# A change to a kernel

A Trainium2 kernel in raw Bass. Each change is traced through the code before it is run; then its result is given, and at the end why.

## The inputs

From the reference program:

~~~python
D_MODEL = 1024
BATCH = 1
SEQ = 2048
DEPTH = 1
HEAD_DIM = 64
MIX_WIDTH = D_MODEL
FOX_HEADS = (MIX_WIDTH // 2) // HEAD_DIM
SWA_Q_HEADS = (MIX_WIDTH // 2) // HEAD_DIM
SWA_KV_HEADS = 2
SWA_GROUP = SWA_Q_HEADS // SWA_KV_HEADS
WINDOW = 128
Q_BLOCK = 128
ROPE_THETA = 10000.0
RMS_EPS = 1e-6
FOX_W = FOX_HEADS * HEAD_DIM
SWA_W = SWA_Q_HEADS * HEAD_DIM
SWA_KV_W = SWA_KV_HEADS * HEAD_DIM
IN_SIZES = (FOX_W, FOX_W, FOX_W, FOX_HEADS, FOX_W, SWA_W, SWA_KV_W, SWA_KV_W, SWA_W)
IN_WIDTH = FOX_W * 4 + FOX_HEADS + SWA_W * 2 + SWA_KV_W * 2
N_META = 16
MIX_WIDTH_2 = D_MODEL
ATTN_WIDTH = MIX_WIDTH_2 // 2
HGRN_WIDTH = MIX_WIDTH_2 - ATTN_WIDTH
ATTN_HEADS = 8
ATTN_HEAD_DIM = ATTN_WIDTH // ATTN_HEADS
KV_RANK = 128
IDX_HEADS = 4
IDX_DIM = 64
TOPK_MAX = 256
HGRN_EXPAND = 128
HGRN_HEADS = HGRN_WIDTH // HGRN_EXPAND
HGRN_CHUNK = 64
REL_BUCKETS = 32
REL_MAX_DIST = 128
DN_ALPHA = (2 * DEPTH) ** 0.25
DN_BETA = (8 * DEPTH) ** -0.25
EPS = 1e-6
def setup_inputs(seed=0):
    out = dict(first_inputs(seed))
    for name, value in second_inputs(seed + 1).items():
        if name != "x":
            out[name + "_2"] = value
    return out
def setup_inputs(seed=0):
    import zlib
    import numpy as np
    out = dict(_drawn_inputs(seed))
    spreads = {}
    factors = {'sinks': 8.0,
     'meta_tokens_2': 6.66,
     'rel_bias_2': 8.0,
     'kv_norm_g_2': 8.0,
     'hgrn_norm_g_2': 2.851,
     'ln_b_2': 2.676}
    for name, (base, spread) in spreads.items():
        noise = np.random.default_rng([zlib.crc32(name.encode()), seed]).standard_normal(out[name].shape)
        drawn = base * np.exp(spread * noise) if base else spread * noise
        out[name] = __import__('jax').numpy.asarray(drawn.astype(out[name].dtype))
    for name, factor in factors.items():
        out[name] = (out[name] * factor).astype(out[name].dtype)
    return out
~~~

## The kernel

This version passes the check below. Parts that the changes do not touch are left out, as marked.

~~~python
import numpy as np
from contextlib import ExitStack
import concourse.bass as bass
from concourse import mybir
F32 = mybir.dt.float32
F32R = mybir.dt.float32r
BF16 = mybir.dt.bfloat16
I32 = mybir.dt.int32
ALU = mybir.AluOpType
ACT = mybir.ActivationFunctionType
AX = mybir.AxisListType
ds = bass.ds
P = 128
S = 2048
# ... lines 15 to 21 left out
class Tally:
    def __init__(self, eng, sem):
        self.eng, self.sem, self.at, self.lap, self.base = eng, sem, 0, 0, 0
    def up(self, ins):
        ins.then_inc(self.sem, 1)
        self.at += 1
        return ins
    def settle(self):
        self.eng.wait_ge(self.sem, self.lap + self.at)
    def enter(self, i, per):
        self.base, self.per, self.lap = self.at, per, i * per
# ... lines 33 to 43 left out
    def sem(self, name):
        self.used.append(self.nc.alloc_semaphore(name=name))
        return self.used[-1]
# ... lines 47 to 52 left out
def stage_modulate(nc, used, x, c, c_act, w_ada, b_ada, g_pre, hT, positions, inv_freq, turns, first_weights):
# ... lines 54 to 60 left out
    with ExitStack() as own:
# ... lines 62 to 66 left out
        ident, ones = m.sb("identA", [P, P]), m.sb("onesA", [P, 1])
# ... lines 68 to 88 left out
        s_const = m.sem("a_constants_made")
# ... lines 90 to 126 left out
        def _(gp):
# ... lines 128 to 131 left out
            gp.affine_select(out=ident[:], in_=ident[:], compare_op=ALU.not_equal, fill=1.0, base=0,
                             pattern=[[-1, P]], channel_multiplier=1).then_inc(s_const, 1)
# ... lines 134 to 183 left out
        def _(v):
# ... lines 185 to 226 left out
            v.sem_inc(s_ang, 1)
            add_weights(4)
            add_weights(5)
            v.wait_ge(s_const, 1)
# ... lines 231 to 271 left out
        def _(pe):
            pe.wait_ge(s_vec, 48)
            pe.wait_ge(s_const, 1)
            pe.matmul(pvec[:, 0:4 * DC], lhsT=vectors[:], rhs=ident[0:4 * DC, 0:4 * DC], start=True, stop=True).then_inc(s_flat, 1)
# ... lines 276 to 300 left out
        self.before = before
# ... lines 302 to 311 left out
def stage_project(nc, used, tag, hT, w, jobs, forget=None, first_weights=None, gate=None, ahead=None, stored=None):
# ... lines 313 to 316 left out
    with ExitStack() as own:
# ... lines 318 to 322 left out
        if any(j.pieces is not None for j in jobs):
# ... lines 324 to 328 left out
        if forget is not None:
            f_src, b_fgate, cum2 = forget
            tri, ones, ident = (m.sb(tag + x, [P, P]) for x in ("tri", "ones", "ident"))
# ... lines 332 to 445 left out
        def _(gp):
            def split(job, n, pl):
# ... lines 448 to 457 left out
                gp.sem_inc(s_tick, 1)
# ... lines 459 to 462 left out
            def constants():
# ... lines 464 to 471 left out
                own_.up(gp.affine_select(out=ident[:], in_=ident[:], compare_op=ALU.not_equal, fill=1.0, base=0,
                                         pattern=[[-1, P]], channel_multiplier=1))
                own_.up(gp.affine_select(out=tri[:], in_=ones[:], compare_op=ALU.is_ge, fill=0.0, base=0,
                                         pattern=[[1, P]], channel_multiplier=-1))
                own_.settle()
                gp.sem_inc(s_tri, 1)
            sweep(gp, split, ((1, constants),))
        @block.tensor
        def _(pe):
# ... lines 481 to 501 left out
            def turn_cum():
                pe.wait_ge(s_cum, 1)
                pe.transpose(pC[:, 2], f_hi[:].bitcast(F32), ident[:])
                pe.transpose(pC[:, 3], f_lo[:], ident[:]).then_inc(s_turn, 1)
# ... lines 506 to 557 left out
        def _(v):
# ... lines 559 to 581 left out
            def run_forget():
# ... lines 583 to 597 left out
                v.sem_inc(s_cum, 1)
# ... lines 599 to 627 left out
HD = 64
H = 8
def make_masks(gp, own_, ident, mask_diag=None, mask_prev=None):
    own_.up(gp.memset(ident, 0.0))
    own_.settle()
    own_.up(gp.affine_select(out=ident, in_=ident, compare_op=ALU.not_equal, fill=1.0, base=0,
                             pattern=[[-1, P]], channel_multiplier=1))
    for mk, op_base in ((mask_diag, 0), (mask_prev, 1)):
# ... lines 636 to 639 left out
        if op_base == 0:
            own_.up(gp.affine_select(out=mk, in_=mk, compare_op=ALU.is_ge, fill=NEG, base=0,
                                     pattern=[[-1, P]], channel_multiplier=1))
        else:
            own_.up(gp.affine_select(out=mk, in_=mk, compare_op=ALU.is_gt, fill=NEG, base=0,
                                     pattern=[[1, P]], channel_multiplier=-1))
# ... lines 646 to 667 left out
    n_ = lambda s: tag + s
# ... lines 669 to 821 left out
        own_ = Tally(v, s_dve)
# ... lines 823 to 882 left out
def stage_turn(nc, used, rows, meta, blocks, hT_meta, HT, stored, ahead):
    NB = 4
    with ExitStack() as own:
        m = Memory(nc, own, used)
        ident = m.sb("identT", [P, P])
# ... lines 888 to 894 left out
        s_m, s_const, s_gp = m.sem("t_meta_loaded"), m.sem("t_identity"), m.sem("t_pool_own")
# ... lines 896 to 912 left out
        def _(gp):
# ... lines 914 to 916 left out
            gp.affine_select(out=ident[:], in_=ident[:], compare_op=ALU.not_equal, fill=1.0, base=0,
                             pattern=[[-1, P]], channel_multiplier=1).then_inc(s_const, 1)
        @block.tensor
        def _(pe):
            pe.wait_ge(s_const, 1)
# ... lines 922 to 982 left out
def stage_recur(nc, used, QH, FH, FHm, IV, IVm, first, norm_g, RR, lift, room, next_queries):
# ... lines 984 to 1009 left out
    for step, h in seq:
        if step in range(NL + 1) or step == "norm":
            order[step, h] = grid
            grid += 1
        elif step in ("values", "turn", "update", "out"):
# ... lines 1015 to 1049 left out
    with ExitStack() as own:
# ... lines 1051 to 1068 left out
        ident = m.sb("identG", [P, P])
# ... lines 1070 to 1086 left out
        s_ident, s_zero, s_const, s_gp, s_dve = (m.sem("g_" + n) for n in ("identity", "products_blank", "constants", "pool_own", "dve_own"))
# ... lines 1088 to 1116 left out
        def _(sp):
# ... lines 1118 to 1149 left out
            def store_lifted(k, what, n):
# ... lines 1151 to 1153 left out
                elif what in ("high", "low"):
# ... lines 1155 to 1158 left out
                elif what == "values":
# ... lines 1160 to 1162 left out
            for step, h in seq:
# ... lines 1164 to 1169 left out
                if (step, h) == ("turn", GH - 1):
                    sp.wait_ge(s_mv, GH)
                    for half in (slice(0, HD), slice(HD, P)):
# ... lines 1173 to 1186 left out
        def _(gp):
            own_ = Tally(gp, s_gp)
            own_.up(gp.memset(ident[:], 0.0))
# ... lines 1190 to 1192 left out
            own_.up(gp.affine_select(out=ident[:], in_=ident[:], compare_op=ALU.not_equal, fill=1.0, base=0,
                                     pattern=[[-1, P]], channel_multiplier=1))
            own_.settle()
            own_.up(gp.tensor_copy(sel[:, 0, :], ident[:]))
            own_.settle()
            gp.sem_inc(s_ident, 1)
            own_.up(gp.memset(ones[:], 1.0))
            own_.up(gp.tensor_scalar(minus[:], ident[:], -1.0, None, ALU.mult))
            own_.settle()
            gp.sem_inc(s_zero, 1)
            for l in range(1, 5):
# ... lines 1204 to 1208 left out
                own_.up(gp.affine_select(out=view, in_=view, compare_op=ALU.is_ge, fill=0.0, base=0,
                                         pattern=[[-2 * w, nb], [0, 2 * w]], channel_multiplier=1))
                own_.settle()
                own_.up(gp.affine_select(out=view, in_=view, compare_op=ALU.is_gt, fill=0.0, base=w,
                                         pattern=[[2 * w, nb], [0, 2 * w]], channel_multiplier=-1))
# ... lines 1214 to 1216 left out
                gp.sem_inc(s_const, 1)
# ... lines 1218 to 1232 left out
        def _(act):
# ... lines 1234 to 1240 left out
            def take_lifted(k, what, n):
# ... lines 1242 to 1246 left out
                elif what == "turn_uk":
                    act.activation(uk[:].rearrange("p j d -> p (j d)"), pL[:], ACT.Copy).then_inc(s_lx, 1)
                    act.wait_ge(s_const, 4)
# ... lines 1250 to 1252 left out
                elif what == "squares":
# ... lines 1254 to 1261 left out
                elif what == "values":
# ... lines 1263 to 1279 left out
            for step, h in seq:
# ... lines 1281 to 1291 left out
                elif step == "prepare":
# ... lines 1293 to 1296 left out
                elif step == "values":
# ... lines 1298 to 1303 left out
                elif step == "turn":
# ... lines 1305 to 1310 left out
                elif step == "out":
# ... lines 1312 to 1323 left out
                elif step == "norm":
# ... lines 1325 to 1334 left out
                elif step in range(1, NL + 1) and WIDE[step - 1] > MERGED:
# ... lines 1336 to 1345 left out
                elif step not in ("prepare", "keys", "queries"):
# ... lines 1347 to 1349 left out
        def _(v):
# ... lines 1351 to 1361 left out
            def level(l, h):
                b, u = h % 2, order[l, h]
                w = WIDE[l - 1]
                if l == 0 or w <= MERGED:
                    if l == 0 and h < 2:
                        v.wait_ge(s_zero, 1)
                    if l and h == 0:
                        v.wait_ge(s_const, l)
                    for g in range(NG):
                        v.wait_ge(s_lv[g], u + 1)
                        to = AT[b][:, columns(g)].rearrange("p (c t) -> p c t", t=P)
                        if l == 0:
                            last = v.tensor_tensor(to, pG[:, g], ident[:].unsqueeze(1).to_broadcast([P, 4, P]), ALU.mult)
# ... lines 1375 to 1388 left out
            for at, (step, h) in enumerate(seq):
# ... lines 1390 to 1400 left out
                elif (step, h) == ("prepare", 0):
# ... lines 1402 to 1412 left out
                elif step == "prepare":
# ... lines 1414 to 1417 left out
                elif step == "keys" and h:
# ... lines 1419 to 1422 left out
                elif step == "queries":
# ... lines 1424 to 1429 left out
                elif step == "update":
# ... lines 1431 to 1449 left out
                elif step == "norm":
# ... lines 1451 to 1458 left out
        def _(pe):
            def beside(step, h, spot):
# ... lines 1461 to 1467 left out
                elif what == "turn_uk":
                    for j in range(4):
                        last = pe.transpose(pL[:, j * P:(j + 1) * P], uk[:, j, :], ident[:])
                elif what == "squares":
# ... lines 1472 to 1474 left out
                elif what == "high":
# ... lines 1476 to 1478 left out
                elif what == "low":
# ... lines 1480 to 1500 left out
            for step, h in seq:
                b = h % 2
                if step in range(NL + 1):
# ... lines 1504 to 1507 left out
                    elif step == 0:
                        pass
                    elif step == 1:
# ... lines 1511 to 1526 left out
                elif step == "values":
                    pe.wait_ge(s_vl, 32 * rank("values", h) + 32)
                    products(step, h, lambda k, t, c: pe.transpose(pX[:, k, c, :], VT[:, tile(t)], ident[:]))
# ... lines 1530 to 1532 left out
                    pe.transpose(pM[0:NMETA, P:2 * P], VT[:, S:E], ident[:]).then_inc(s_mv, 1)
                elif step == "turn":
                    pe.wait_ge(s_kup, level_rank(NL, h) + 1)
                    products(step, h, lambda k, t, c: pe.transpose(pX[:, k, c, :], KS[b][:, tile(t)], ident[:]))
                    pe.wait_ge(s_mkc, rank(step, h))
                    pe.wait_ge(s_mvc, 2 * (h // 2) + 2)
                    pe.transpose(pM[0:NMETA, 0:P], KS[b][:, S:E], ident[:]).then_inc(s_mk, 1)
                elif step == "update":
# ... lines 1541 to 1548 left out
                elif step == "out":
# ... lines 1550 to 1560 left out
                elif step == "norm":
# ... lines 1562 to 1571 left out
QB4 = 512
NJ = S // QB4
class Head:
    def __init__(self, z, g, v, q=None, k=None, raw=None, cum=None, sink=None):
        self.z, self.g, self.v, self.q, self.k = z, g, v, q, k
        self.raw, self.cum, self.sink = raw, cum, sink
        self.local = raw is not None
class Sweep:
    def __init__(self, heads, meta):
        self.heads, self.meta = heads, meta
        self.units, self.chunks, self.blocks = [], [], []
        self.unit0, self.chunk0, self.chunk_of = [], [], []
        self.head_unit0, self.head_chunk0, self.head_block0 = [], [], []
        for h in range(len(heads)):
# ... lines 1586 to 1588 left out
            for j in range(NJ):
                self.unit0.append(len(self.units))
                self.chunk0.append(len(self.chunks))
# ... lines 1592 to 1599 left out
        self.chunk0.append(len(self.chunks))
        self.head_unit0.append(len(self.units))
        self.lead = max(len(self.tiles(h, NJ - 1)) for h in range(len(heads))) + 5
# ... lines 1603 to 1613 left out
        for B, unit in enumerate(self.unit0[:-1]):
            last = done[self.chunk0[B + 1] - 1]
# ... lines 1616 to 1620 left out
    def parts(self, h, i):
        return 1 if self.heads[h].local else -(-self.seen(i) // QB4)
    def tiles(self, h, j):
        if self.heads[h].local:
            return range(max(0, 4 * j - 1), 4 * j + 4)
        return range(-(-self.seen(4 * j + 3) // P))
    def columns(self, h, j, kt):
        if self.heads[h].local:
            return max(0, kt - 4 * j) * P, min(QB4, (kt - 4 * j + 2) * P)
        return max(0, kt * P - self.meta - j * QB4), QB4
# ... lines 1631 to 1634 left out
def mask_tile_col(j, kt):
    return max(0, kt * P - NMETA - j * QB4) // P * P
MASK_TILES = [(j, kt) for j in range(NJ) for kt in range(4 * j + 5)]
MASK_WIDTHS = [QB4 - mask_tile_col(j, kt) for j, kt in MASK_TILES]
# ... lines 1639 to 1643 left out
def stage_attend(nc, used, tag, heads, NB, lent, ahead, late=(), rel=None, turns=None, sinks=None, follow=None):
    meta = 0 if rel is None else NMETA
    sw = Sweep(heads, meta)
    NH, NK, U, NBL = len(heads), meta + S, len(sw.units), len(sw.blocks)
    NKT = -(-NK // P)
    PVLAG, TAIL, SR, PR = (2, 10, 3, 3) if rel is None else (3, 11, 3, 4)
    HALF, GATES, OUTS = QB4 // 2, 4, 4 if rel is None else 2
    local_no = {h: n for n, h in enumerate(h for h in range(NH) if heads[h].local)}
    plain_no = {h: sum(1 for g in range(h) if g % NB == h % NB and not heads[g].local)
                for h in range(NH) if not heads[h].local}
    sink_no = {B: n for n, B in enumerate(B for B in range(NBL) if heads[sw.blocks[B][0]].local)}
    sink_block = {n: B for B, n in sink_no.items()}
    with ExitStack() as own:
        m = Memory(nc, own, used)
        n_ = lambda s: tag + s
        ident = m.sb(n_("ident"), [P, P])
        identb = m.sb(n_("identb"), [P, P], BF16)
        ident_r = m.sb(n_("identr"), [P, P], F32R)
        QA, QL = ([m.sb(n_(f"{x}{b}"), [P, S], F32R) for b in range(NB)] for x in ("QA", "QL"))
        KA, KL = ([m.sb(n_(f"{x}{b}"), [P, NK], F32R) for b in range(NB)] for x in ("KA", "KL"))
        vv = m.sb(n_("vv"), [P, NB, NKT, P])
        PT = m.sb(n_("PT"), [P, PR, QB4])
        mxc = m.sb(n_("mxc"), [P, 2, 4, NJ + 1])
        Mx = m.sb(n_("Mx"), [P, 4 if rel is None else 1, P], F32R)
        Mx_columns = Mx[:, :, 96] if rel is None else Mx[:, 0].rearrange("p (r c) -> p r c", r=4)[:, :, 0]
        zz = m.sb(n_("zz"), [P, GATES, QB4])
        w, oz = (m.sb(n_(x), [P, 2, HALF]) for x in ("w", "oz"))
        G = m.sb(n_("G"), [P, OUTS, HALF])
        if rel is None:
            maskf = m.sb(n_("maskf"), [P, 2, 2, P])
            mask = m.sb(n_("mask"), [P, 2, 2, P], BF16)
            last_mask = m.sb(n_("lastmask"), [P, QB4], BF16)
            junk = maskf[:].rearrange("p z a b -> p (z a b)").bitcast(BF16).rearrange("p (z k) -> p z k", z=2)
        else:
# ... lines 1678 to 1680 left out
            junk = m.sb(n_("junk"), [P, 2, QB4], BF16)
            biasf = m.sb(n_("biasf"), [P, 2, 2, BAND])
            bias = m.sb(n_("bias"), [P, 2, 3, BAND], F32R)
        if local_no:
            cosT, sinT, rqs, rks = (lent[:, 2 * z:2 * z + 2].rearrange("p a b -> p (a b)") for z in range(4))
            rq, rk = (m.sb(n_(x), [P, S]) for x in ("rq", "rk"))
            snk, snk8 = m.sb(n_("snk"), [P, H]), m.sb(n_("snk8"), [P, H])
            es = m.sb(n_("es"), [P, 2, QB4])
            only = m.sb(n_("only"), [P, P])
        pM = m.ps(n_("pM"), [P, 2, QB4])
# ... lines 1691 to 1697 stand in the diff
        s_hi = [m.sem(n_(f"high_parts_loaded{b}")) for b in range(NB)]
        s_lo = [m.sem(n_(f"low_parts_loaded{b}")) for b in range(NB)]
        s_cum = [m.sem(n_(f"cum_loaded{b}")) for b in range(NB)]
        s_v = [m.sem(n_(f"values_loaded{b}")) for b in range(NB)]
        s_z = [m.sem(n_(f"gates_loaded{b}")) for b in range(GATES)]
# ... lines 1703 to 1716 left out
        if local_no:
            s_tab, s_rk = m.sem(n_("turn_tables_loaded")), m.sem(n_("raw_keys_loaded"))
            s_snk = m.sem(n_("sinks_loaded"))
            s_es = m.sem(n_("sink_exponentials"))
        lower, upper = slice(0, HD), slice(HD, P)
# ... lines 1722 to 1731 left out
        def chunk_keys(h, j, r, c):
            i = 4 * j + r
            if heads[h].local:
                return max(0, i - 1) * P, (i + 1) * P
            return c * QB4, min((c + 1) * QB4, sw.seen(i))
        def near(i, c, wd):
            first = i * P - BACK
            a, b = max(first, c * QB4, 0), min(first + BAND, c * QB4 + wd)
            return (a - c * QB4, a - first, b - a) if b > a else None
        def near_turned(j, kt):
            first = kt * P - NMETA
            a, b = max(first, j * QB4), min(first + BAND, (j + 1) * QB4)
            return (a - j * QB4, a - first, b - a) if b > a else None
        if follow is not None:
            def pieces(b):
                return [t[b][:, z * D:(z + 1) * D] for t in (QA, QL, KA, KL) for z in range(2)]
# ... lines 1748 to 1752 left out
            programs = follow(m, OutPlace(
                pieces(gone), pieces(going), parts[0:2], parts[2:4], rq[:].rearrange("p (b k t) -> p b k t", b=2, k=DC),
                rk[:].rearrange("p (b d) -> p b d", b=2), zz[:].rearrange("p (b a) k -> p b (a k)", b=2),
                es[:].rearrange("p a b -> p (a b)"),
# ... lines 1757 to 1759 left out
        def _(sp):
            def load_head(h):
                b, hd = h % NB, heads[h]
# ... lines 1763 to 1772 left out
                if not hd.local:
                    if rel is None:
                        sp.dma_start(QA[b][lower].bitcast(F32), hd.q[0]).then_inc(s_hi[b], 16)
                    sp.dma_start(KA[b][lower].bitcast(F32), hd.k[0]).then_inc(s_hi[b], 16)
                if hd.cum is not None:
                    if h < NB:
                        sp.wait_ge(s_blank[b], 1)
                    sp.dma_start(KA[b][HD:HD + 2, :].bitcast(F32), hd.cum).then_inc(s_cum[b], 16)
# ... lines 1781 to 1789 left out
            def load_values(h):
# ... lines 1791 to 1793 left out
                if meta:
                    sp.dma_start(vv[0:NMETA, b, NT, 0:HD], heads[h].v[NT * P:E]).then_inc(s_v[b], 16)
                sp.dma_start(vv[:, b, 0:NT, 0:HD], heads[h].v[0:NT * P].rearrange("(t p) d -> p t d", p=P)
# ... lines 1797 to 1802 left out
            def store(B):
                h, j = sw.blocks[B]
                sp.wait_ge(s_norm, B + 1)
                for z, half in enumerate((lower, upper)):
                    at = j * QB4 + z * HALF
                    sp.dma_start(heads[h].g[:, at:at + HALF], G[half, B % OUTS]).then_inc(s_st[B % OUTS], 16)
# ... lines 1809 to 1812 left out
            def load_turned_masks(j):
                tiles = list(sw.tiles(0, j))
                first, last = MASK_AT[j, 0], MASK_AT[j, tiles[-1]]
                nk, end = sw.keys(j, tiles[-1]), last + QB4 - mask_tile_col(j, tiles[-1])
                sp.dma_start(mkt[:, first:last], MKT[:, first:last]).then_inc(s_mt[j], 16)
                sp.dma_start(mkt[0:nk, last:end], MKT[0:nk, last:end]).then_inc(s_mt[j], 16)
            if local_no:
                sp.dma_start(snk[:], sinks.to_broadcast([P, H])).then_inc(s_snk, 16)
# ... lines 1821 to 1832 left out
            for h in range(1, NB):
                load_head(h)
                load_values(h)
                if local_no and h == 1:
# ... lines 1837 to 1840 left out
            for B in range(NBL):
# ... lines 1842 to 1848 left out
                if (h, j) == ((NH - 1, 0) if follow is None else (NH - 3, 2)):
                    sp.wait_ge(s_part, 2 * (NH - 1 if rel is not None else len(local_no)))
# ... lines 1851 to 1860 left out
                return
            for b in range(OUTS):
                sp.wait_ge(s_st[b], 32 * (NBL // OUTS))
        @block.gpsimd
        def _(gp):
            own_ = Tally(gp, s_gp)
# ... lines 1867 to 1891 stand in the diff
            def ones_beside_values(b):
                step(gp.memset(vv[:, b, :, HD:P], 1.0))
                gp.sem_inc(s_ones[b], 1)
            def blank(b):
                step(gp.memset(KA[b][HD:P, :].bitcast(F32), 0.0))
                step(gp.memset(KA[b][96:97, :].bitcast(F32), -1.0))
                gp.sem_inc(s_blank[b], 1)
                step(gp.memset(QA[b][HD:P, :].bitcast(F32), 0.0))
                if heads[0].cum is not None:
                    step(gp.memset(QA[b][HD:HD + 2, :].bitcast(F32), 1.0))
                gp.sem_inc(s_blank[b], 1)
# ... lines 1903 to 1911 left out
            PIECES = [slice(at, at + QB4) for at in range(0, S, QB4)]
# ... lines 1913 to 1920 left out
            def load_raw(h):
                q, k = heads[h].raw
                for dst, src, sem in ((rk, k, s_rk), (rq, q, s_rq)):
                    if src is not None:
                        for z in range(4):
                            row = HD // 2 * (z % 2)
                            gp.dma_start(dst[z * 32:z * 32 + 32, :], src[row:row + 32]).then_inc(sem, 16)
                for dst, src, sem in ((rks, k, s_rk), (rqs, q, s_rq)):
                    if src is not None:
                        for z in range(4):
                            row = HD // 2 * (1 - z % 2)
                            gp.dma_start(dst[z * 32:z * 32 + 32, :], src[row:row + 32]).then_inc(sem, 16)
            def split_local(h):
                n, b = local_no[h], h % NB
                if n == 0:
                    gp.wait_ge(s_tab, 128)
                if heads[h].raw[1] is not None:
# ... lines 1938 to 1943 left out
                else:
                    gp.wait_ge(s_blank[b], 2)
                for at in PIECES:
                    own_.up(gp.tensor_copy(QA[b][lower, at], rq[lower, at]))
                    own_.up(gp.tensor_copy(KA[b][lower, at], rk[lower, at]))
                own_.settle()
                gp.sem_inc(s_part, 1)
# ... lines 1951 to 1956 left out
                for at in PIECES:
                    own_.up(gp.tensor_tensor(QL[b][lower, at], rq[lower, at], QA[b][lower, at].bitcast(F32), ALU.subtract))
# ... lines 1959 to 1962 left out
                gp.sem_inc(s_part, 1)
            def split_queries(h):
# ... lines 1965 to 1968 left out
                for at in PIECES:
                    own_.up(gp.tensor_copy(QA[b][lower, at], rq[lower, at]))
                own_.settle()
                gp.sem_inc(s_part, 1)
                for at in PIECES:
                    own_.up(gp.tensor_copy(QL[b][upper, at], rq[upper, at]))
                for at in PIECES:
                    own_.up(gp.tensor_tensor(QL[b][lower, at], rq[lower, at], QA[b][lower, at].bitcast(F32), ALU.subtract))
                own_.settle()
                gp.sem_inc(s_part, 1)
# ... lines 1979 to 1984 stand in the diff
            if locals_:
                gp.wait_ge(s_lo[0], 64)
                load_raw(locals_[0])
            for h in range(NH if rel is not None else 0):
                split_bias(h)
# ... lines 1990 to 2003 left out
        def _(pe):
            def max_scores(n):
                h, j, r, c = sw.chunks[n]
                b, i, hd = h % NB, 4 * j + r, heads[h]
                k0, k1 = chunk_keys(h, j, r, c)
                wd = k1 - k0
                if n == sw.head_chunk0[h]:
                    if hd.local:
                        pe.wait_ge(s_part, 2 * local_no[h] + 1)
                    elif rel is None:
                        pe.wait_ge(s_hi[b], 32 * plain_no[h] + 32)
                    else:
                        if h >= 1:
                            pe.wait_ge(s_part, 2 * h - 1)
                        pe.wait_ge(s_hi[b], 16 * plain_no[h] + 16)
# ... lines 2019 to 2031 stand in the diff
                last = pe.matmul(bank, lhsT=QA[b][0:96, i * P:(i + 1) * P], rhs=KA[b][0:96, k0:k1],
                                 start=True, stop=True)
                if rel is not None and near(i, c, wd):
                    to, frm, k = near(i, c, wd)
                    last = pe.matmul(pM[:, n % 2, to:to + k], lhsT=ident_r[:], rhs=bias[:, b, 0, frm:frm + k],
                                     start=False, stop=True, skip_group_check=True)
# ... lines 2038 to 2043 stand in the diff
                    last = pe.matmul(pR[:, r], lhsT=Mx[:, r], rhs=ident_r[:], start=True, stop=True)
                last.then_inc(s_tr, 1)
            def scores(u):
                h, j, kt = sw.units[u]
                hd, b, B, k = heads[h], h % NB, h * NJ + j, u % SR
# ... lines 2049 to 2054 stand in the diff
                    if j == 0:
                        if hd.local:
                            pe.wait_ge(s_part, 2 * local_no[h] + 2)
                        elif rel is None:
                            pe.wait_ge(s_lo[b], 64 * plain_no[h] + 64)
                        else:
# ... lines 2061 to 2067 left out
                keys, queries = slice(kt * P, kt * P + nk), slice(j * QB4 + c0, j * QB4 + c1)
                bank = pS[0:nk, k, c0:c1]
                pe.matmul(bank, lhsT=KA[b][:, keys], rhs=QA[b][:, queries], start=True, stop=False)
                last = pe.matmul(bank, lhsT=KL[b][:, keys], rhs=QL[b][:, queries], start=False, stop=True)
                if hd.local:
                    a = P if kt == 4 * j - 1 else 0
                    near_mask = mask[:, 1].rearrange("p a b -> p (a b)")[:, a:a + c1 - c0]
                    last = pe.matmul(bank, lhsT=identb[:], rhs=near_mask, start=False, stop=True, skip_group_check=True)
                elif rel is None and kt >= 4 * j:
                    last = pe.matmul(pS[:, k, c0:c0 + P], lhsT=identb[:], rhs=mask[:, 1, 0], start=False, stop=True,
                                     skip_group_check=True)
                if rel is not None:
                    if near_turned(j, kt):
                        to, frm, wd = near_turned(j, kt)
                        for z in (1, 2):
                            last = pe.matmul(pS[0:nk, k, to:to + wd], lhsT=ident_r[:, 0:nk], rhs=bias[:, b, z, frm:frm + wd],
                                      start=False, stop=True, skip_group_check=True)
                last.then_inc(s_sc, 1)
            def values(u):
# ... lines 2087 to 2095 left out
                        pe.wait_ge(s_v[b], (32 if meta else 16) * (h // NB + 1))
                if heads[h].local and u == sw.unit0[B]:
                    n = sink_no[B]
                    pe.wait_ge(s_es, n + 1)
                    pe.matmul(pO[:, B % 2], lhsT=only[:], rhs=es[:, n % 2], start=True, stop=True)
                pe.wait_ge(s_ex if rel is None else s_masked, u + 1)
# ... lines 2102 to 2108 stand in the diff
                for n in chunks_at(u):
                    max_scores(n)
                if 0 <= u < U:
                    scores(u)
                if 0 <= u - PVLAG < U:
                    values(u - PVLAG)
# ... lines 2115 to 2117 left out
        def _(act):
# ... lines 2119 to 2126 left out
            def max_rows(B):
                h, j = sw.blocks[B]
                act.wait_ge(s_tr, B + 1)
                if rel is None:
                    last = act.activation(QA[h % NB][96:P, j * QB4:(j + 1) * QB4], pR[96:P].rearrange("p a b -> p (a b)"),
                                          ACT.Copy)
                else:
                    for r in range(4):
                        at = j * QB4 + r * P
                        last = act.activation(QA[h % NB][96:97, at:at + P], pR[32 * r:32 * r + 1, 0], ACT.Copy)
                last.then_inc(s_mr, 1)
            def load_gate(B):
# ... lines 2139 to 2142 left out
                for half in (lower, upper):
                    act.dma_start(zz[half, B % GATES], heads[h].z[:, j * QB4:(j + 1) * QB4]).then_inc(s_z[B % GATES], 16)
            def gate(B):
                h, j = sw.blocks[B]
                act.wait_ge(s_z[B % GATES], 32 * (B // GATES) + 32)
                act.activation(zz[upper, B % GATES], zz[upper, B % GATES], ACT.Exp, scale=-1.0).then_inc(s_ez, 1)
            def sink(B):
                h, j = sw.blocks[B]
                if heads[h].local:
# ... lines 2152 to 2157 stand in the diff
            if rel is not None:
                for j in range(NJ):
                    at = slice(j * QB4, (j + 1) * QB4)
                    act.activation(QA[0][lower, at], rq[lower, at], ACT.Copy).then_inc(s_fh, 1)
                for j in range(NJ):
                    at = slice(j * QB4, (j + 1) * QB4)
# ... lines 2164 to 2166 left out
            act.wait_ge(s_const, 1)
# ... lines 2168 to 2184 left out
        def _(v):
            own_ = Tally(v, s_dve)
            def take_max(n):
# ... lines 2188 to 2192 left out
                if rel is not None:
                    at = OFF[i] + i * NMETA + c * QB4
                    seen = chosen[:, at:at + wd]
                elif heads[h].local:
                    seen = mask[:, 0].rearrange("p a b -> p (a b)")[:, 2 * P - wd:2 * P]
                elif c == sw.parts(h, i) - 1:
                    seen = last_mask[:, QB4 - wd:QB4]
# ... lines 2200 to 2213 left out
                p = PT[0:nk, u % PR, c0:c1]
                v.scalar_tensor_tensor(p, p, CAP, mkt[0:nk, at + c0:at + c1], ALU.min, ALU.mult).then_inc(s_masked, 1)
            def max_columns(B):
                h, j = sw.blocks[B]
                v.wait_ge(s_mx, sw.chunk0[B + 1])
# ... lines 2219 to 2225 stand in the diff
                    v.sem_inc(s_stat, 1)
                    return
                runs = [(r, sw.parts(h, 4 * j + r)) for r in range(4)]
                for n in sorted(set(p for _, p in runs)):
                    a, b = min(r for r, p in runs if p == n), max(r for r, p in runs if p == n) + 1
# ... lines 2231 to 2247 left out
            def finish(B):
                v.wait_ge(s_oz, B + 1)
                if B >= OUTS:
                    v.wait_ge(s_st[B % OUTS], 32 * (B // OUTS))
                own_.settle()
# ... lines 2253 to 2276 stand in the diff
                    masked(u - 1)
                for n in chunks_at(u):
                    h, j = sw.chunks[n][0:2]
                    if rel is not None and h == 0 and n == sw.chunk0[j]:
                        v.wait_ge(s_mk[j], 64)
                    take_max(n)
                    if n + 1 in sw.chunk0:
                        max_columns(sw.chunk0.index(n + 1) - 1)
# ... lines 2285 to 2299 left out
def stage_choose(nc, used, blocks, hT_meta, HT, w, strips, QI, KW, MK, MKT, first_weights, next_head):
    CH = 512
    FREE = TOPK // P
    NQ = NT - FREE
# ... lines 2304 to 2312 left out
    for n, (z, s) in enumerate(tiles):
        if n in (NS - 2, NS):
            products += [(n, 2 * z), (n + 1, 2 * z), (n, 2 * z + 1), (n + 1, 2 * z + 1)]
        elif n not in (NS - 1, NS + 1):
# ... lines 2317 to 2345 left out
    def runs(i, kt0):
        j, out = i // 4, []
        for z, kt in enumerate(group(i, kt0)):
            at = MASK_AT[j, kt] + i % 4 * P - mask_tile_col(j, kt)
            if out and keys_of(i, kt) == P and at - out[-1][1] == out[-1][2] * QB4:
# ... lines 2351 to 2357 left out
    with ExitStack() as own:
# ... lines 2359 to 2362 left out
        ident, causal = m.sb("identI", [P, P]), m.sb("causalI", [P, P])
        identb = m.sb("identbI", [P, P], BF16)
# ... lines 2365 to 2367 left out
        found, key, cand, low, mask = (m.sb(n + "I", [P, NQ], I32) for n in ("found", "key", "cand", "low", "msk"))
        ones, bits = m.sb("onesbI", [P, NQ], I32), m.sb("bitsI", [P, BITS], I32)
        T, count, want, bump, quota = (m.sb(n + "I", [P, NQ]) for n in ("T", "count", "want", "bump", "quota"))
# ... lines 2371 to 2383 left out
        s_first = m.sem("c_first_weights_high")
# ... lines 2385 to 2390 left out
        s_in, s_const, s_gp, s_dve, s_act = (m.sem("i_" + n) for n in (
# ... lines 2392 to 2409 left out
        def wait_mask(eng, i):
            if i < FREE:
                eng.wait_ge(s_const, 1)
# ... lines 2413 to 2467 left out
        def _(gp):
            own_ = Tally(gp, s_gp)
            make_masks(gp, own_, ident[:], causal[:])
            for ins in (gp.tensor_copy(identb[:], ident[:]), gp.memset(mk_free[:], 0.0)):
# ... lines 2472 to 2480 left out
            gp.sem_inc(s_const, 1)
# ... lines 2482 to 2516 left out
            gp.sem_inc(s_bits, 1)
# ... lines 2518 to 2525 left out
        def _(pe):
# ... lines 2527 to 2555 left out
            def turn_mask(n):
# ... lines 2557 to 2560 left out
                for kt in group(i, kt0):
                    rows = keys_of(i, kt)
                    last = pe.matmul(pS[0:rows, n % 4 // 2, n % 2, (kt - kt0) * P:(kt - kt0 + 1) * P],
                                     lhsT=mk(i)[:, kt * P:kt * P + rows], rhs=identb[:], start=True, stop=True)
                last.then_inc(s_mt, 1)
            for p in range(NP_):
                product(p)
                if p == LATER:
                    pe.wait_ge(s_const, 1)
                    pe.wait_ge(s_in, 16)
                    for t in range(NT):
                        last = pe.transpose(pS[:, 1, 1, t * IH:(t + 1) * IH], w_T[:, t * P:(t + 1) * P],
                                            ident[0:IH, 0:IH])
# ... lines 2574 to 2583 left out
        def _(act):
# ... lines 2585 to 2608 left out
            def mask_out(n):
# ... lines 2610 to 2627 left out
                for z, at, many, rows in runs(i, kt0):
# ... lines 2629 to 2631 left out
                    to = MKT[:, at:at + (many - 1) * QB4 + P]
                    to = bass.AP(to.tensor, to.offset, [list(to.ap[0]), [QB4, many], [1, P]])
# ... lines 2634 to 2639 left out
            act.activation(w_part[0][0][:], early[:], ACT.Copy).then_inc(s_first, 1)
# ... lines 2641 to 2652 left out
            for r in range(BITS):
# ... lines 2654 to 2661 left out
                act.sem_inc(s_counted, 1)
# ... lines 2663 to 2677 left out
        def _(v):
            own_ = Tally(v, s_dve)
            def step(ins):
                own_.up(ins)
                own_.settle()
            v.wait_ge(s_first, 1)
# ... lines 2684 to 2703 left out
            v.wait_ge(s_const, 1)
# ... lines 2705 to 2731 left out
            for r in range(BITS):
                if r:
                    step(v.tensor_tensor(T[:].bitcast(I32), found[:], bits[:, r:r + 1].to_broadcast([P, NQ]), ALU.bitwise_xor))
                v.sem_inc(s_cand, 1)
# ... lines 2736 to 2740 left out
                step(v.tensor_tensor(mask[:], count[:], want[:], ALU.is_le))
                step(v.copy_predicated(found[:], mask[:], T[:].bitcast(I32)))
# ... lines 2743 to 2748 left out
            step(v.tensor_tensor(mask[:], count[:], bump[:], ALU.is_ge))
# ... lines 2750 to 2753 left out
            step(v.tensor_tensor(low[:], low[:], mask[:], ALU.add))
            step(v.tensor_scalar(cand[:], key[:], 16, None, ALU.logical_shift_right))
            step(v.tensor_scalar(mask[:], low[:], 16, None, ALU.logical_shift_right))
            step(v.tensor_tensor(cand[:], cand[:], mask[:], ALU.add))
# ... lines 2758 to 2763 left out
            for i in ROWS[FREE:]:
# ... lines 2765 to 2776 left out
                v.sem_inc(s_take, 1)
SCRATCH_ROW = H * HD
def build_program(nc, x, c, positions, w_ada, b_ada, g_pre, w_in, b_fgate, sinks, w_out, g_post, meta_tokens,
                  rel_bias, lb_raw, w_in_2, kv_norm_g, w_uk, w_uv, hgrn_norm_g, w_out_2, ln_g, ln_b,
                  inv_freq, buckets, buckets_turned, out):
    def rows_of(t, h):
        return t[h * HD:(h + 1) * HD]
    def scratch(name, shape, dt=F32):
        return nc.dram_tensor("scratch_" + name, shape, dt, kind="Internal").ap()
    def lent_weights(w, to, sems, first=0):
# ... lines 2787 to 2793 left out
    VF, QKB = scratch("vf", (S, HALF + H + 2 * HD)), scratch("qkb", (HALF + 2 * HD, S))
    cum2 = scratch("cum", (2, H + 1, S))
    turns = scratch("turns", (3, 32, S))
    GT = scratch("gated", (2 * HALF, S))
    with ExitStack() as first:
        gate_row = first.enter_context(nc.sbuf_tensor("gate_row", [P, D], F32))
        with ExitStack() as rows:
            hT = [rows.enter_context(nc.sbuf_tensor(n, [P, DC, S], F32R)) for n in ("hT_high", "hT_low")]
            wide = (HALF + H + 2 * HD) // 2
# ... lines 2803 to 2816 left out
        def plain(h):
            return Head(rows_of(ZT, h), rows_of(GT, h), VF[:, h * HD:(h + 1) * HD], q=[rows_of(t, h) for t in QK],
# ... lines 2819 to 2824 left out
        heads = [plain(0), plain(1)]
# ... lines 2826 to 2923 left out
~~~

## The check

Each version is built for the chip and then run in the instruction-level simulator with its race detector on. The run must end, and the outputs must be finite and agree with the reference within bounds. A version can fail by a data race, a semaphore race, a deadlock, NaN or inf, wrong values, a read of memory that it has not written, or a refusal by the build. The simulator fills memory that was never written with NaN and refuses most reads of bytes that still belong to an earlier tile.

## Change 1, to the kernel above

~~~diff
--- before.py
+++ after.py
@@ -1691,7 +1691,7 @@
         pS = m.ps(n_("pS"), [P, SR, QB4])
         pR = m.ps(n_("pR"), [P, 4, P])
         pO = m.ps(n_("pO"), [P, 2, QB4])
-        s_const = m.sem(n_("constants_made"))
+        s_const, s_first = m.sem(n_("constants_made")), m.sem(n_("first_block_blanks"))
         s_gp, s_dve = m.sem(n_("pool_own")), m.sem(n_("dve_own"))
         s_blank = [m.sem(n_(f"blank_rows{b}")) for b in range(NB)]
         s_ones = [m.sem(n_(f"ones_beside_values{b}")) for b in range(NB)]
@@ -1867,25 +1867,33 @@
             def step(ins):
                 own_.up(ins)
                 own_.settle()
-            step(gp.memset(Mx[:].bitcast(F32), 0.0))
-            step(gp.memset(ident[:], 0.0))
-            step(gp.affine_select(out=ident[:], in_=ident[:], compare_op=ALU.not_equal, fill=1.0, base=0,
-                                  pattern=[[-1, P]], channel_multiplier=1))
-            step(gp.tensor_copy(identb[:], ident[:]))
-            step(gp.tensor_copy(ident_r[:], ident[:]))
-            if rel is None:
+            def identities():
+                step(gp.memset(ident[:], 0.0))
+                step(gp.affine_select(out=ident[:], in_=ident[:], compare_op=ALU.not_equal, fill=1.0, base=0,
+                                      pattern=[[-1, P]], channel_multiplier=1))
+                step(gp.tensor_copy(identb[:], ident[:]))
+                step(gp.tensor_copy(ident_r[:], ident[:]))
+            if rel is not None:
+                step(gp.memset(Mx[:].bitcast(F32), 0.0))
+                identities()
+                gp.sem_inc(s_const, 1)
+            else:
                 step(gp.memset(maskf[:], 0.0))
                 for z, part, sign, op in ((0, 1, 1, ALU.is_ge), (0, 0, -1, ALU.is_gt), (1, 0, -1, ALU.is_ge), (1, 1, 1, ALU.is_gt)):
                     step(gp.affine_select(out=maskf[:, z, part], in_=maskf[:, z, part], compare_op=op, fill=NEG, base=0,
                                           pattern=[[-sign, P]], channel_multiplier=sign))
-                step(gp.tensor_copy(mask[:], maskf[:]))
                 step(gp.memset(last_mask[:], 0.0))
                 step(gp.tensor_copy(last_mask[:, QB4 - P:QB4], maskf[:, 0, 1]))
-            if local_no:
-                step(gp.memset(es[:], 0.0))
-                step(gp.memset(only[:], 0.0))
-                step(gp.memset(only[96:97, HD:P], 1.0))
-            gp.sem_inc(s_const, 1)
+                step(gp.tensor_copy(mask[:], maskf[:]))
+                step(gp.memset(Mx[:].bitcast(F32), 0.0))
+                gp.sem_inc(s_const, 1)
+                identities()
+                gp.sem_inc(s_const, 1)
+                step(gp.memset(QA[0][HD:P, QB4:].bitcast(F32), 0.0))
+                step(gp.memset(QA[0][HD:HD + 2, QB4:].bitcast(F32), 1.0))
+                gp.sem_inc(s_blank[0], 1)
+                step(gp.memset(KA[0][96:97, :].bitcast(F32), -1.0))
+                gp.sem_inc(s_blank[0], 1)
             if rel is not None:
                 step(gp.memset(QA[0][HD:P, :].bitcast(F32), 0.0))
                 gp.sem_inc(s_blank[0], 1)
@@ -1979,6 +1987,10 @@
             locals_ = sorted(local_no)
             if rel is None:
                 ones_beside_values(0)
+                step(gp.memset(es[:], 0.0))
+                step(gp.memset(only[:], 0.0))
+                step(gp.memset(only[96:97, HD:P], 1.0))
+                gp.sem_inc(s_const, 1)
                 for b in range(1, NB):
                     blank(b)
                     ones_beside_values(b)
@@ -2019,13 +2031,17 @@
                         if h < NB:
                             pe.wait_ge(s_blank[b], 2)
                     if hd.cum is not None:
-                        if h < NB:
+                        if h == 0:
+                            pe.wait_ge(s_first, 1)
+                        elif h < NB:
                             pe.wait_ge(s_blank[b], 2)
                         pe.wait_ge(s_cum[b], 16 * (h // NB) + 16)
                     if rel is not None:
                         pe.wait_ge(s_bias, 2 * h + 1)
                 if rel is not None and h == 0 and n == sw.chunk0[j]:
                     pe.wait_ge(s_fh, j + 1)
+                if rel is None and n == sw.chunk0[1]:
+                    pe.wait_ge(s_blank[0], 2)
                 if n >= 2:
                     pe.wait_ge(s_mx, n - 1)
                 bank = pM[:, n % 2, 0:wd]
@@ -2038,6 +2054,8 @@
                 last.then_inc(s_max, 1)
             def turn_max(B):
                 pe.wait_ge(s_stat, B + 1)
+                if B == 0 and rel is None:
+                    pe.wait_ge(s_const, 2)
                 if B:
                     pe.wait_ge(s_mr, B)
                 for r in range(4 if rel is None else 1):
@@ -2049,6 +2067,8 @@
                 (c0, c1), nk = sw.columns(h, j, kt), sw.keys(j, kt)
                 if u == sw.unit0[B]:
                     pe.wait_ge(s_mr, B + 1)
+                    if u == 0 and rel is None:
+                        pe.wait_ge(s_blank[0], 3)
                     if rel is not None and h == 0:
                         pe.wait_ge(s_fh, NJ + j + 1)
                         pe.wait_ge(s_fl, j + 1)
@@ -2102,7 +2122,8 @@
                 pe.matmul(pO[:, B % 2, c0:c1], lhsT=vv[0:nk, b, kt, :], rhs=PT[0:nk, u % PR, c0:c1],
                           start=(kt == 0 and not heads[h].local), stop=(heads[h].local or u + 1 == sw.unit0[B + 1]),
                           skip_group_check=heads[h].local).then_inc(s_pv, 1)
-            pe.wait_ge(s_const, 1)
+            if rel is not None:
+                pe.wait_ge(s_const, 1)
             for u in steps():
                 if turned_at(u) is not None:
                     turn_max(turned_at(u))
@@ -2152,6 +2173,8 @@
                     n = sink_no[B]
                     if n >= 2:
                         act.wait_ge(s_pv, sw.unit0[sink_block[n - 2]] + 1)
+                    if n == 0:
+                        act.wait_ge(s_const, 3)
                     act.wait_ge(s_mr, B + 1)
                     act.activation(es[96:P, n % 2], QA[h % NB][96:P, j * QB4:(j + 1) * QB4].bitcast(F32), ACT.Exp,
                                    bias=snk[96:P, heads[h].sink:heads[h].sink + 1], scale=-0.125).then_inc(s_es, 1)
@@ -2219,7 +2242,10 @@
                 if B:
                     v.wait_ge(s_tr, B)
                 if heads[h].local:
-                    n = sink_no[B]
+                    if sink_no[B] == 0:
+                        v.wait_ge(s_snk, 16)
+                        own_.up(v.tensor_scalar(snk8[:], snk[:], 8.0, None, ALU.mult))
+                        own_.settle()
                     own_.up(v.tensor_tensor(Mx_columns, mxc[:, B % 2, :, 0],
                                             snk8[:, heads[h].sink:heads[h].sink + 1].to_broadcast([P, 4]), ALU.max))
                     own_.settle()
@@ -2253,24 +2279,18 @@
                 v.tensor_tensor(G[:, B % OUTS], oz[:, B % 2], w[:, B % 2], ALU.mult).then_inc(s_norm, 1)
             own_.up(v.memset(KA[0][HD:P, :].bitcast(F32), 0.0))
             own_.settle()
-            v.memset(KA[0][96:97, :].bitcast(F32), -1.0).then_inc(s_blank[0], 1)
             if rel is None:
-                own_.up(v.memset(QA[0][HD:P, :].bitcast(F32), 0.0))
-                own_.settle()
-                if heads[0].cum is not None:
-                    own_.up(v.memset(QA[0][HD:HD + 2, :].bitcast(F32), 1.0))
-                    own_.settle()
                 v.sem_inc(s_blank[0], 1)
+                own_.up(v.memset(QA[0][HD:P, 0:QB4].bitcast(F32), 0.0))
+                own_.settle()
+                v.memset(QA[0][HD:HD + 2, 0:QB4].bitcast(F32), 1.0).then_inc(s_first, 1)
             else:
+                v.memset(KA[0][96:97, :].bitcast(F32), -1.0).then_inc(s_blank[0], 1)
                 for j in range(NJ):
                     at = slice(j * QB4, (j + 1) * QB4)
                     v.wait_ge(s_fh, j + 1)
                     v.tensor_tensor(QL[0][lower, at], rq[lower, at], QA[0][lower, at].bitcast(F32), ALU.subtract
                                     ).then_inc(s_fl, 1)
-            if local_no:
-                v.wait_ge(s_snk, 16)
-                own_.up(v.tensor_scalar(snk8[:], snk[:], 8.0, None, ALU.mult))
-                own_.settle()
             v.wait_ge(s_const, 1)
             for u in steps():
                 if rel is not None and 0 <= u - 1 < U:
~~~

### Trace

1. Hunks in order, all in stage_attend and mostly for `rel is None`.
 - A new semaphore `s_first` is allocated.
 - Pool's opening is reordered: masks, `Mx`, `s_const`+1, identities, `s_const`+1, then `QA[0][HD:P, QB4:]` and `s_blank[0]`+1, then row 96 of `KA[0]` and `s_blank[0]`+1.
 - The `es` and `only` blanks move after `ones_beside_values(0)`, with a third `s_const`.
 - PE's first chunk of head 0 waits `s_first`, and `chunk0[1]` waits `s_blank[0]` 2.
 - `turn_max(0)` waits `s_const` 2, and `scores(0)` waits `s_blank[0]` 3.
 - PE's opening `s_const` wait remains only for `rel`.
 - ScalarE's first `sink` waits `s_const` 3.
 - VectorE's `snk8` product moves into the first local `max_columns`.
 - VectorE's opening blanks all of `KA[0][HD:P]` (`s_blank[0]`+1), then the first 512 columns of `QA[0]` (`s_first`).

2. Masks on Pool. `junk` is a view of `maskf`, so could VectorE scribble on `maskf` while Pool still reads it? The two reads, into `last_mask` and into `mask`, each go through `step`, which settles on `s_gp`. They stand before the first `gp.sem_inc(s_const, 1)`, and VectorE waits `s_const` 1 before its loop. `Mx` is also zeroed before that increment, so `max_columns` writes it afterwards.

3. Identities. Dropping PE's opening wait leaves `ident_r` and `identb` to later waits. For `rel is None`, the first printed reader is `turn_max(0)`, which multiplies with `rhs=ident_r[:]` after `s_const` 2. That value requires the increment after `identities()`. `identb` and `mask[:, 1]` are read in `scores`, which first waits `s_mr` 1; that comes from ScalarE after `s_tr` 1, which PE raises after the same wait. The bias product in `max_scores` belongs to `rel` only.

4. `es`, `only` and `snk8`. ScalarE writes `es[96:P, 0]` only after `s_const` 3, which follows the three settled memsets. PE reads `only` and `es` after `s_es` n+1, so it inherits that order. `sink_no[B] == 0` is the first local block, and `s_snk` 16 plus `settle` precede the first printed read of `snk8`. The operands are SBUF fp32 on VectorE. For the second half of `es`, n = 1 comes later on the same ScalarE stream.

5. `QA[0]` by columns. Chunks of block 0 read queries in columns 0 to 511, covered by VectorE's two memsets and `s_first` 1. Block 1 starts at column 512 and needs Pool's blank and its two rows of ones. Could `s_blank[0] >= 2` pass without them? The three increments are VectorE V, Pool G1 and Pool G2, with G1 before G2, so any two include G1. Value 2 therefore does imply the `QA` blanks. ScalarE's `max_rows(0)` writes rows 96 to 127 in columns 0 to 511, apart from Pool's columns; `max_rows(1)` comes after PE passed the `chunk0[1]` wait. The columns are sound.

6. `s_blank[0]` at value 1. The unchanged loader has `if h < NB: sp.wait_ge(s_blank[b], 1)` and then `sp.dma_start(KA[b][HD:HD+2, :]..., hd.cum)`. The printed lines show `load_head` for h from 1; head 0's call lies in left-out lines, but PE waits `s_cum[0]` 16 for h = 0, and this is the printed raiser of it. In the old code both increments for head 0 came from VectorE, in order, after the `KA` zeroing. Now V is `v.sem_inc(s_blank[0], 1)` after that zeroing, while G1 is Pool's, after a blank of `QA`. Does Pool wait for anything of VectorE before G1? Its printed waits are `settle` on its own `s_gp`; nothing looks at `s_blank` or `s_dve`.

7. Running both orders of step 6. In the likely timing, VectorE finishes one memset early, V takes the count to 1 and SP goes on; Pool still has its masks, `Mx` and identities to make. G1 later takes it to 2, unordered with SP's wait. In the other legal order, G1 comes first, SP passes at 1, and the DMA writes rows 64 and 65 while VectorE zeroes rows 64 to 127. So one wait can be met by different increments from two unsynchronised engines. The Trainium skill's architecture page says engines run in parallel and synchronise only through semaphores, so an expected speed orders nothing.

8. Row 96 of `KA[0]`. VectorE runs `v.memset(KA[0][HD:P, :]..., 0.0)`, which includes row 96. Pool then writes `step(gp.memset(KA[0][96:97, :]..., -1.0))` with no wait on V. The old row-96 write stood on VectorE after `own_.settle()`; moving it removed that order. If Pool came first, the row would end at 0. This is an unordered write against a write on the same bytes, hence a data race too. In Pool's program it stands after G1.

9. `scores(0)` waits `s_blank[0]` 3, which requires all of V, G1 and G2, so the reader is safe against both writers, though their mutual order stays open. Nothing waits in a circle: Pool's opening depends on no other engine, and VectorE's opening memsets stand before its `s_const` wait. No deadlock follows from these lines. In `rel`, the order of `Mx`, identities and `s_const` keeps its former sense, and the full count of `s_blank[0]` remains Pool plus VectorE.

10. Weighing. Under the likely timing the numbers would be right, so wrong values are not the expected sign. Two faults hold on every schedule as missing orders: SP's `s_blank[0] >= 1`, which either V or G1 can meet, and the row-96 writes. The semaphore fault is met first, because G1 precedes Pool's row-96 memset by a whole settled step. The forecast is a semaphore race on `blank_rows0`, with the data race on `KA[0]` close behind.

Verdict before the run: it fails with a semaphore race (chance of passing: 4 in 100).

### Result

The version failed with a semaphore race.

~~~text
SemaphoreRace: Pool (I-4918) increments semaphore 185:f_blank_rows0 from 1 to 2 and is not ordered after SP (I-4452)'s wait for it >= 1, which can be met by DVE (I-12602) (incremented it to 1) and also by this update: on hardware the wait may pass after either.
~~~

## Trying a fix

Steps 6 and 7 found it: SP (I-4452) waits for f_blank_rows0 >= 1, met by DVE (I-12602) or Pool (I-4918). A repair must order Pool's first increment after VectorE's; a Pool wait there also orders the two row-96 writes of step 8.

~~~diff
--- before.py
+++ after.py
@@ -1892,4 +1892,5 @@
                 step(gp.memset(QA[0][HD:P, QB4:].bitcast(F32), 0.0))
                 step(gp.memset(QA[0][HD:HD + 2, QB4:].bitcast(F32), 1.0))
+                gp.wait_ge(s_blank[0], 1)
                 gp.sem_inc(s_blank[0], 1)
                 step(gp.memset(KA[0][96:97, :].bitcast(F32), -1.0))
~~~

Only VectorE can now bring `s_blank[0]` to 1. Pool's increments to 2 and 3 follow the one that SP's wait counts, so they cannot meet it instead, and Pool's -1.0 follows VectorE's settled zeroing. VectorE raises the count before any wait on Pool, so no circle forms. The counts stay 1, 2 and 3. The remaining risk is a second fault in left-out lines, for example around the moved blanks or `snk8`; the printed waits cover both. Chance of passing: 88 in 100.

The patched version passed the check.

The run confirms that Pool's wait for `s_blank[0]` 1 removes the reported race and leaves no other that the check sees; the patched version was not run on a chip. The patch cures the fault and keeps the whole change. It gives up Pool's freedom to raise its first increment, and to do its work from there on, before VectorE's zeroing. The sentence before the run that a repair "must order Pool's first increment after VectorE's" is too strict: a separate semaphore for Pool's increments could mend the first fault, but the two row-96 writes would still need an order.

## Why change 1 failed

The rule comes from the message: a wait must not be open to different increments that nothing orders. An increment that the wait did not count is safe when it is ordered after the wait, or after the increments that the wait counted. In the kernel before the change both increments for head 0 in this branch came from VectorE, in order.

The second rule concerns row 96: two engines that write the same bytes need an order between them. Before the change VectorE's `own_.settle()` gave it.

A chip could be harmed: if Pool came first, SP's load could land in rows 64 and 65 before VectorE zeroes them. The message shows the other order, in which VectorE's increment came first.

The trace in hindsight. The forecast was right. Steps 6 and 7 decided it. The message confirms the SP wait, whose call for head 0 step 6 noted as left out.

One slip in step 10: "G1 precedes Pool's row-96 memset by a whole settled step". The row-96 memset is the very next Pool instruction after that `gp.sem_inc`, with no settled step between; the order itself stands.

The second fault, step 8's unordered row-96 writes, is not reported by the message. The patched version closes it with the same `gp.wait_ge(s_blank[0], 1)`, which stands before Pool's first increment and so before that memset too.

To carry over. When work moves to another engine but keeps its old semaphore, list every wait on that semaphore, low thresholds included, and check that only the intended increment can meet each; also check that writes formerly ordered by one engine's `settle` still have an order.
